# A change to a kernel

A Trainium2 kernel in raw Bass for eight cores. Each change is traced through the code before it is run; then its result is given, and at the end why.

## The inputs

From the reference program:

~~~python
D_MODEL = 1024
BATCH = 8
SEQ = 2048
DEPTH = 1
DEC_BATCH = 128
DEC_SEQ = 1
GLA_HEADS = 4
GLA_DK = 128
GLA_DV = 256
GLA_RANK = 16
GLA_TAU = 16.0
HGRN_HEADS = 8
HGRN_EXPAND = 128
HGRN_DV = 128
CHUNK = 64
DEEPNORM_ALPHA = (2.0 * DEPTH) ** 0.25
DEEPNORM_BETA = (8.0 * DEPTH) ** -0.25
NORM_EPS = 1e-5
GLA_K = GLA_HEADS * GLA_DK
GLA_V = GLA_HEADS * GLA_DV
HGRN_K = HGRN_HEADS * HGRN_EXPAND
HGRN_V = HGRN_HEADS * HGRN_DV
SPLITS = (GLA_K, GLA_K, GLA_V, GLA_V, GLA_RANK, HGRN_K, HGRN_K, HGRN_V, HGRN_V, D_MODEL, D_MODEL)
IN_DIM = int(sum(SPLITS))
SPLIT_POINTS = [int(s) for s in np.cumsum(SPLITS)[:-1]]
def setup_inputs(seed: int = 0) -> dict:
    key = jax.random.key(seed)
    ks = jax.random.split(key, 16)
    f32 = jnp.float32
    nrm = lambda k, shape, s: (jax.random.normal(k, shape, f32) * s)
    return {
        "x_prompt": nrm(ks[0], (BATCH, SEQ, D_MODEL), 1.0),
        "x_sample": nrm(ks[1], (DEC_BATCH, DEC_SEQ, D_MODEL), 1.0),
        "state_gla": nrm(ks[2], (DEPTH, DEC_BATCH, GLA_HEADS, GLA_DK, GLA_DV), 1.0),
        "state_hgrn": nrm(ks[3], (DEPTH, DEC_BATCH, HGRN_HEADS, HGRN_EXPAND, HGRN_DV), 0.5),
        "w_in": nrm(ks[4], (DEPTH, D_MODEL, IN_DIM), D_MODEL ** -0.5),
        "w_gate_lr": nrm(ks[5], (DEPTH, GLA_RANK, GLA_K), GLA_RANK ** -0.5),
        "b_gate_lr": nrm(ks[6], (DEPTH, GLA_K), 0.1),
        "gla_norm_g": 1.0 + nrm(ks[7], (DEPTH, GLA_HEADS, GLA_DV), 0.02),
        "w_br_gla": nrm(ks[8], (DEPTH, GLA_V, D_MODEL), DEEPNORM_BETA * GLA_V ** -0.5),
        "hgrn_lb_param": nrm(ks[9], (DEPTH + 1, HGRN_K), 0.1),
        "hgrn_norm_g": 1.0 + nrm(ks[10], (DEPTH, HGRN_HEADS, HGRN_DV), 0.02),
        "w_br_hgrn": nrm(ks[11], (DEPTH, HGRN_V, D_MODEL), DEEPNORM_BETA * HGRN_V ** -0.5),
        "w_out": nrm(ks[12], (DEPTH, D_MODEL, D_MODEL), DEEPNORM_BETA * D_MODEL ** -0.5),
        "ln_g": 1.0 + nrm(ks[13], (DEPTH, D_MODEL), 0.02),
        "ln_b": nrm(ks[14], (DEPTH, D_MODEL), 0.02),
    }
~~~

## The kernel

This version passes the check below. Parts that the changes do not touch are left out, as marked.

~~~python
import numpy as np
import concourse.bass as bass
import concourse.mybir as mybir
from concourse.bass_utils import run_bass_kernel_spmd
F32 = mybir.dt.float32
BF16 = mybir.dt.bfloat16
AF = mybir.ActivationFunctionType
ALU = mybir.AluOpType
NCORES = 8
D = 1024
T = 2048
NS = 16
TT = T + NS
NBLK = 4
BLK = 512
# ... lines 16 to 24 left out
QSC = 128.0 ** -0.5
# ... lines 26 to 31 left out
    def up(self, *tag, by=1):
        self.n += by
        self.events[tag] = self.n
        return by
    def at(self, *tag):
        return 1 if self.known is None else self.known[tag]
# ... lines 38 to 40 left out
        self.gla = self.u < 4
        self.nh = 1 if self.gla else 2
# ... lines 43 to 51 left out
    def i(self, h):
        return self.s % 2 if self.gla else h
# ... lines 54 to 60 left out
    def alloc(self, name, shape, dtype):
        size = 2 if dtype == BF16 else 4
        for s in shape[1:]:
            size *= s
        size = (size + 63) // 64 * 64
        assert self.cur + size <= self.top, (name, self.cur, size, self.top)
        t = self.nc.alloc_sbuf_tensor_at(name, list(shape), dtype, offset=self.cur)
        self.cur += size
        return t
def build_program(known):
# ... lines 71 to 91 left out
    R = nc.alloc_psum_tensor("R", [128, 2048], F32)
    O = nc.alloc_psum_tensor("O", [128, 1024], F32)
    X = nc.alloc_psum_tensor("X", [128, 1024], F32)
    sb = SBAlloc(nc)
# ... lines 96 to 99 left out
    ident_b = sb.alloc("identb", [128, 128], BF16)
    U4 = sb.alloc("U4", [128, 4, 128], BF16)
# ... lines 102 to 113 left out
    one_t = sb.alloc("one_t", [128, 1], F32)
    eps2 = sb.alloc("eps2", [128, 1], F32)
    warm = sb.alloc("warm", [128, 64], F32)
# ... lines 117 to 129 left out
    sq = [sb.alloc(f"sq{i}", [128, 512], F32) for i in range(2)]
    g = [sb.alloc(f"g{i}", [128, 512], F32) for i in range(2)]
    region3 = sb.cur
    sb.cur = region
    wga = sb.alloc("wga", [128, 8, 16], BF16)
    wlr = sb.alloc("wlr", [16, 512], BF16)
    gaT = sb.alloc("gaT", [16, TT], BF16)
    assert sb.cur <= region2 + 4096
# ... lines 138 to 144 stand in the diff
    G = [sb.alloc(f"G{i}", [128, 2, 512], F32) for i in range(2)]
    P = sb.alloc("P", [128, 4, 256], F32)
    Sbf = [sb.alloc(f"Sbf{i}", [128, 4, 256], BF16) for i in range(2)]
# ... lines 148 to 156 left out
    sb.cur = region
# ... lines 158 to 171 left out
    sb.cur = (nc.sbuf_base + 63) // 64 * 64 + 8 * TT * 2 + 16 * TT * 2
    xt = [sb.alloc(f"xt{i}", [128, D], F32) for i in range(8)]
    sigs = {}
    def sig(name):
        sigs[name] = Sig(nc, name, known)
        return sigs[name]
    steps = [Step(s) for s in range(32)]
# ... lines 179 to 184 left out
    ld_c = sig("ld_c")
    ld_lbp, ld_wga, ld_wlr, ld_gc = sig("ld_lbp"), sig("ld_wga"), sig("ld_wlr"), sig("ld_gc")
    ld_x = [sig(f"ld_x{b}") for b in range(5)]
    ld_x0 = [sig(f"ld_x0_{j}") for j in range(4)]
    ld_w = [[sig(f"ld_w{i}_{j}") for j in range(4)] for i in range(2)]
    ld_S0 = [sig(f"ld_S0{i}") for i in range(2)]
# ... lines 191 to 196 stand in the diff
    st_y = [sig(f"st_y{i}") for i in range(8)]
    const_pool, const_dve, lb_act = sig("const_pool"), sig("const_dve"), sig("lb_act")
    fill_done, mm1_done, u_done = sig("fill_done"), sig("mm1_done"), sig("u_done")
    o_done, ssq_done, smp_done = sig("o_done"), sig("ssq_done"), sig("smp_done")
    f1_done, f2_done = sig("f1_done"), sig("f2_done")
# ... lines 202 to 208 stand in the diff
    mrg_dve, z_dve, ln_dve = sig("mrg_dve"), sig("z_dve"), sig("ln_dve")
    ebl_pool, qe_pool, conv_pool = sig("ebl_pool"), sig("qe_pool"), sig("conv_pool")
    t1_pool, s0b_pool, fin_pool = sig("t1_pool"), sig("s0b_pool"), sig("fin_pool")
    mt_pool, y_pool = sig("mt_pool"), sig("y_pool")
    ring = []
    bank_of = {}
    def group_step(k):
        return 4 * (k // 4) + 2 + k % 4
    def sp_program(e):
        e.dma_start(out=fin[:, 128:256], in_=wga_d).then_inc(ld_wga.s, ld_wga.up(by=16))
        e.dma_start(out=P[0:16, 0:2, :].rearrange("p c t -> p (c t)"), in_=wlr_d).then_inc(ld_wlr.s, ld_wlr.up(by=16))
        e.dma_start(out=negb[:], in_=bgl_d).then_inc(ld_c.s, ld_c.up(by=16))
# ... lines 221 to 235 stand in the diff
                u = k // 4
                e.wait_ge(fin_pool.s, fin_pool.at(u, 0 if u < 4 else 1))
                e.dma_start(out=pf_d[u], in_=fin[:]).then_inc(st_fin.s, st_fin.up(u, by=16))
            if k + 2 < 32:
                e.wait_ge(st_S0[sl].s, st_S0[sl].at(k))
                e.wait_ge(s0b_pool.s, s0b_pool.at(k))
                sp_load(e, k + 2)
# ... lines 243 to 248 left out
        e.dma_start(out=lng[:], in_=lng_d).then_inc(ld_lng.s, ld_lng.up(by=16))
        e.dma_start(out=lnb[:], in_=lnb_d).then_inc(ld_lnb.s, ld_lnb.up(by=16))
# ... lines 251 to 256 left out
        for ti in range(ntile):
# ... lines 258 to 261 left out
            e.wait_ge(y_pool.s, y_pool.at(ti))
            e.dma_start(out=y_d[r0:r0 + m, :], in_=xt[ti % 8][0:m, :]).then_inc(
# ... lines 264 to 269 stand in the diff
    def sp_rows(e, k):
        u, r = k // 4, 4 * (k % 4)
        p = u % 2
        nk = 128 if u < 4 else 256
        if k > 0:
            e.wait_ge(smp_done.s, smp_done.at("out", k - 1, 1))
        e.wait_ge(s_dve.s, s_dve.at("kt", u))
        e.dma_start(out=krow[:, :, 0:nk], in_=s_kt[p][r:r + 4, 0:nk]).then_inc(ld_kr.s, ld_kr.up(k, by=16))
        e.dma_start(out=vrow[:], in_=s_v[p][r:r + 4, :]).then_inc(ld_vr.s, ld_vr.up(k, by=16))
# ... lines 279 to 285 left out
    def pool_program(e):
# ... lines 287 to 301 left out
        e.affine_select(out=U4[:], in_=U4[:], pattern=[[0, 4], [1, 128]], compare_op=ALU.is_ge, fill=0.0,
                        base=0, channel_multiplier=-1).then_inc(const_pool.s, const_pool.up("U4"))
        e.wait_ge(const_pool.s, const_pool.at("m1"))
        e.memset(msk[:, :, 0:1], 0.0).then_inc(const_pool.s, const_pool.up("msk"))
        for b in range(1, 4):
            e.dma_start(out=xT[:, :, b * BLK:(b + 1) * BLK],
                        in_=xb_d[b].rearrange("p (c t) -> p c t", c=8)).then_inc(ld_x[b].s, ld_x[b].up(by=16))
        pool_ebl(e, steps[0], 0)
        for s in range(NSTEP + 1):
            st = steps[s] if s < NSTEP else None
            p = steps[s - 1] if s > 0 else None
            if st is not None and st.u < 7:
                for j in ((0, 1), (2,), (3,), ())[st.b]:
                    if j < (3 if st.u + 1 < 4 else 4):
                        if st.u > 0:
                            e.wait_ge(fill_done.s, fill_done.at("v", 4 * st.u - 1, 1))
                        pool_weights(e, st.u + 1, j)
            elif st is not None and st.b < 2:
                e.wait_ge(fill_done.s, fill_done.at("v", 27, 1))
                pool_fw(e, st.b)
            elif st is None:
# ... lines 323 to 328 stand in the diff
            if st is not None and st.gla:
                if s + 1 < 16:
# ... lines 331 to 355 stand in the diff
                mt_pool.s, mt_pool.up(k))
            if k in last_of and items[k][0] < 4:
# ... lines 358 to 372 left out
    def pool_t1(e, p):
        for j in range(2):
            e.wait_ge(rstd_act.s, rstd_act.at(p.s, "r"))
            e.tensor_tensor(G[p.w2][:, j, :], G[p.w2][:, j, :], rst[:, 0 if p.gla else j, :], op=ALU.mult).then_inc(
                t1_pool.s, t1_pool.up(p.s, j))
# ... lines 378 to 385 left out
    def pool_ebl(e, st, h):
        e.wait_ge(gate_act.s, gate_act.at(st.s, h, "E"))
        e.tensor_copy(EbL[st.s % 4][h][:], Eb[st.i(h)][:, :, 127]).then_inc(ebl_pool.s, ebl_pool.up(st.s, h))
# ... lines 389 to 402 left out
    def pool_samples(e, s):
        for k in range(32):
            if group_step(k) == s:
                pool_copy(e, k)
# ... lines 407 to 411 left out
    def pe_bank(e, key, reader, *tag):
        n = len(ring)
        if n >= 4:
            before, before_tag = ring[n - 4]
            e.wait_ge(before.s, before.at(*before_tag))
# ... lines 417 to 433 stand in the diff
        bank = pe_bank(e, ("ga", 0), ga_act, 0)
        e.wait_ge(const_dve.s, const_dve.at("wga"))
        for c in range(8):
            if c % 2 == 0:
                e.wait_ge(ld_x0[c // 2].s, ld_x0[c // 2].at())
            mm = e.matmul(bank[0:16, :], lhsT=wga[:, c, :], rhs=xT[:, c, 0:BLK], start=(c == 0), stop=(c == 7))
            if c % 2 == 1 and c < 7:
                pe_zeros(e, 8)
        mm.then_inc(fill_done.s, fill_done.up("ga", 0))
        e.wait_ge(const_dve.s, const_dve.at("wlr"))
# ... lines 444 to 450 stand in the diff
            if st.gla:
                pe_gla(e, st, p)
# ... lines 453 to 460 left out
    def pe_gla(e, st, p):
# ... lines 462 to 488 left out
        if p is not None:
            pe_output(e, p, 0)
        pe_v(e, st, 1)
        pe_late(e, s)
        if p is not None:
            pe_ssq(e, p)
    def pe_hgrn(e, st, p):
        s = st.s
# ... lines 497 to 518 stand in the diff
        n = BLK if b < 4 else NS
        bank = pe_bank(e, ("ga", b), ga_act, b)
        for c in range(8):
            mm = e.matmul(bank[0:16, 0:n], lhsT=wga[:, c, :], rhs=xT[:, c, b * BLK:b * BLK + n], start=(c == 0),
                          stop=(c == 7))
        mm.then_inc(fill_done.s, fill_done.up("ga", b))
    def pe_a(e, st):
        bank = pe_bank(e, ("a", st.s), gate_act, st.s, 0, "x")
        e.wait_ge(ga_act.s, ga_act.at(st.b))
        e.matmul(bank, lhsT=wlr[:, st.u * 128:(st.u + 1) * 128], rhs=gaT[:, st.t0:st.t0 + BLK], start=True,
                 stop=True).then_inc(fill_done.s, fill_done.up("a", st.s))
# ... lines 530 to 532 left out
    def pe_fm(e, st, name, h):
        if name == "f":
            base, width, reader, tag = st.wf, 256, gate_act, (st.s, h, "tanh")
        elif name == "r":
            base, width, reader, tag = st.wr, 256, silu_act, (st.s, "r", h)
        elif name == "k":
            base, width, reader, tag = st.wk, 128, ke_dve, (st.s, 0)
        elif st.gla:
            base, width, reader, tag = st.wq, 128, qe_dve, (st.s, 0)
        else:
            base, width, reader, tag = st.wq, 256, silu_act, (st.s, "q", h)
        if h == 0 and name != "k":
            pe_wait_weights(e, st, base)
        bank = pe_bank(e, (name, st.s, h), reader, *tag)
        for c in range(8):
            col = base + c * width + h * 128
            mm = e.matmul(bank, lhsT=wu[st.slot][:, col:col + 128], rhs=xT[:, c, st.t0:st.t0 + BLK], start=(c == 0),
                          stop=(c == 7))
        mm.then_inc(fill_done.s, fill_done.up(name, st.s, h))
    def pe_v(e, st, i):
        if i == 0:
            pe_wait_weights(e, st, st.wv)
        bank = pe_bank(e, ("v", st.s, i), v_dve, st.s, i)
        for j in range(2):
            for c in range(8):
                t0 = st.t0 + (2 * i + j) * 128
                mm = e.matmul(bank[:, j * 256:(j + 1) * 256], lhsT=xT[:, c, t0:t0 + 128],
                              rhs=wu[st.slot][:, st.wv + c * 256:st.wv + (c + 1) * 256], start=(c == 0), stop=(c == 7))
        mm.then_inc(fill_done.s, fill_done.up("v", st.s, i))
    def pe_mm1(e, p, h):
        i = p.i(h)
        e.wait_ge(ke_dve.s, ke_dve.at(p.s, h))
        if p.gla:
# ... lines 566 to 579 stand in the diff
                e.wait_ge(rstd_act.s, rstd_act.at(p.s - 1, "ln"))
        for c in range(4):
            x0 = c * 256 if p.gla else h * 512 + c * 128
            e.matmul(X[:, x0:x0 + p.dv], lhsT=kd[i][:, c, :], rhs=vbf[p.w2][:, c, vs], start=True, stop=True).then_inc(
                u_done.s, u_done.up(p.s, h, c))
    def pe_output(e, p, h):
        i = p.i(h)
        e.wait_ge(mask_dve.s, mask_dve.at(p.s, h))
        for j in (range(2) if p.gla else (h,)):
            e.wait_ge(conv_pool.s, conv_pool.at(p.s, j))
            if p.s > 0:
                e.wait_ge(on_dve.s, on_dve.at(p.s - 1, j))
            for c in range(4):
                out = O[:, j * 512 + c * 128:j * 512 + (c + 1) * 128]
                first = p.b == 0 and c == 0
                mm = e.matmul(out, lhsT=vbf[p.w2][:, c, j * 128:(j + 1) * 128], rhs=ATb[i][:, c, :], start=True,
                              stop=first)
# ... lines 597 to 603 stand in the diff
        if p.gla:
            e.matmul(X[:, 0:512], lhsT=ones_g[:], rhs=sqr[:, 0, :], start=True, stop=False)
            mm = e.matmul(X[:, 0:512], lhsT=ones_g[:], rhs=sqr[:, 1, :], start=False, stop=True)
        else:
            e.matmul(X[:, 0:512], lhsT=ones_h[:], rhs=sqr[:, 0, :], start=True, stop=True)
            e.wait_ge(sq_act.s, sq_act.at(p.s, 1))
            mm = e.matmul(X[:, 512:1024], lhsT=ones_h[:], rhs=sqr[:, 1, :], start=True, stop=True)
        mm.then_inc(ssq_done.s, ssq_done.up(p.s))
    def pe_early(e, s):
        for k in range(32):
            if group_step(k) == s - 1:
                pe_readout(e, k)
    def pe_mid(e, s):
        st = steps[s]
        for k in range(32):
            if group_step(k) == s:
                pe_outer(e, k)
        if st.b == 0:
            pe_sample(e, st.u)
# ... lines 623 to 629 stand in the diff
        bank = pe_bank(e, ("smp", u), s_dve, "v", u)
        w = wu[st.slot]
        if st.gla:
# ... lines 633 to 648 left out
        for c in range(8):
            mm = e.matmul(bank[0:NS, 256:512], lhsT=xT[:, c, T:TT], rhs=w[:, st.wv + c * 256:st.wv + (c + 1) * 256],
                          start=(c == 0), stop=(c == 7))
        mm.then_inc(smp_done.s, smp_done.up("p", u))
    def pe_keys(e, u):
        p = u % 2
        e.wait_ge(s_dve.s, s_dve.at("kb", u))
        bank = pe_bank(e, ("kt", u), s_dve, "kt", u)
# ... lines 657 to 677 left out
    def pe_readout(e, k):
        u = k // 4
        p = u % 2
        e.wait_ge(s0b_pool.s, s0b_pool.at(k))
        bank = pe_bank(e, ("ro", k), so_dve, k)
        for n in range(4):
            for j in range(2):
                q = 4 * (k % 4) + n
                mm = e.matmul(bank[:, j * 4 + n:j * 4 + n + 1], lhsT=S0b[:, n, j * 128:(j + 1) * 128],
                              rhs=s_qb[p][:, 0 if u < 4 else j, q:q + 1], start=True, stop=True)
        mm.then_inc(smp_done.s, smp_done.up("ro", k))
    def pe_sample_ssq(e, u):
        e.wait_ge(s_act.s, s_act.at("sq", u))
        bank = pe_bank(e, ("ssq", u), s_act, "ln", u)
        if u < 4:
            e.matmul(bank[:, 0:NS], lhsT=ones_g[:], rhs=s_sq[:, 0, :], start=True, stop=False)
            mm = e.matmul(bank[:, 0:NS], lhsT=ones_g[:], rhs=s_sq[:, 1, :], start=False, stop=True)
        else:
            mm = e.matmul(bank[:, 0:2 * NS], lhsT=ones_h[:], rhs=s_sq[:].rearrange("p j t -> p (j t)"), start=True,
                          stop=True)
        mm.then_inc(smp_done.s, smp_done.up("ssq", u))
    def pe_merge(e):
        p = steps[31]
        for k, (dc, b) in enumerate(items):
            t0, n = tb[b], tb[b + 1] - tb[b]
            if b == 0:
                e.wait_ge(ld_fw[dc % 4].s, ld_fw[dc % 4].at(dc))
            for i in range(4):
# ... lines 706 to 714 stand in the diff
                elif k == 2 and i == 0:
                    pe_ssq(e, p)
                    pe_readout(e, 30)
                    pe_outer(e, 31)
                elif k == 3 and i == 0:
                    pe_readout(e, 31)
                elif k == 4 and i == 0:
                    pe_sample_ssq(e, 7)
                w0 = (dc % 2) * 4096 + i * 1024
                w = wu[(dc % 4) // 2]
                if i < 2:
                    bank = pe_bank(e, ("mg", k, i), th_act, k, i)
                else:
                    bank = pe_bank(e, ("mg", k, i), mrg_dve, k, i - 2)
                    if k == 6 and i == 2:
                        e.wait_ge(on_dve.s, on_dve.at(31, 1))
                    elif k == 8 and i == 2:
                        e.wait_ge(son_dve.s, son_dve.at(7, 1))
                for c in range(8):
# ... lines 734 to 737 left out
                    mm = e.matmul(bank[:, 0:n], lhsT=w[:, w0 + c * 128:w0 + (c + 1) * 128], rhs=rhs, start=(c == 0),
                                  stop=(c == 7))
                mm.then_inc(f1_done.s, f1_done.up(k, i))
    def pe_final(e):
        e.wait_ge(ld_wo.s, ld_wo.at())
        for ti in range(ntile):
            r0 = ti * 128
            m = min(128, TT - r0)
            bank = (O, X)[ti % 2]
# ... lines 747 to 749 left out
            for hh in range(2):
                for c in range(8):
                    mm = e.matmul(bank[0:m, hh * 512:(hh + 1) * 512], lhsT=mT[:, c, r0:r0 + m],
                                  rhs=wo[:, c, hh * 512:(hh + 1) * 512], start=(c == 0), stop=(c == 7))
            mm.then_inc(f2_done.s, f2_done.up(ti))
    def act_program(e):
# ... lines 756 to 762 left out
        for s in range(NSTEP):
            st = steps[s]
            p = steps[s - 1] if s > 0 else None
            if st.gla:
# ... lines 767 to 773 left out
                e.activation(out=warm[:, 2 * s:2 * s + 1], in_=one_t[:], func=AF.Exp).then_inc(warm_act.s, warm_act.up(s, "exp"))
# ... lines 775 to 778 left out
                elif p is not None:
                    act_squares(e, p)
                if p is not None:
                    act_rstd(e, p)
                act_sample_second(e, s)
            else:
                for h in range(2):
                    e.wait_ge(fill_done.s, fill_done.at("f", s, h))
                    if s > 16:
# ... lines 788 to 811 stand in the diff
                    e.activation(out=Eb[h][:].rearrange("p c t -> p (c t)"), in_=g[h][:], func=AF.Exp).then_inc(
# ... lines 813 to 821 stand in the diff
            x = xt[ti % 8]
            r = rs2[ti % 4]
            e.wait_ge(ln_dve.s, ln_dve.at(ti, "mean"))
            if ti > 0:
                e.wait_ge(norm_act.s, norm_act.at(ti - 1, "sq"))
            e.activation(out=sqj[0:m, :], in_=x[0:m, :], func=AF.Square, bias=nm[ti % 4][0:m, :],
                         accum_out=vs2[ti % 4][0:m, :]).then_inc(norm_act.s, norm_act.up(ti, "sq"))
            e.wait_ge(norm_act.s, norm_act.at(ti, "sq"))
# ... lines 830 to 848 left out
    def act_silu_r(e, st, j):
        e.wait_ge(fill_done.s, fill_done.at("r", st.s, j))
        if st.s >= 2:
            e.wait_ge(on_dve.s, on_dve.at(st.s - 2, j))
        e.activation(out=G[st.w2][:, j, :], in_=bank_of["r", st.s, j], func=AF.Silu).then_inc(
            silu_act.s, silu_act.up(st.s, "r", j))
# ... lines 855 to 874 left out
    def act_squares(e, p):
        e.wait_ge(o_done.s, o_done.at(p.s, 1))
        e.activation(out=sqr[:].rearrange("p j t -> p (j t)"), in_=O[:], func=AF.Square).then_inc(
            sq_act.s, sq_act.up(p.s, 0))
    def act_square(e, p, h):
        e.wait_ge(o_done.s, o_done.at(p.s, h))
        e.activation(out=sqr[:, h, :], in_=O[:, h * 512:(h + 1) * 512], func=AF.Square).then_inc(
            sq_act.s, sq_act.up(p.s, h))
    def act_rstd(e, p):
        n = 512 if p.gla else 1024
        r = rst[:].rearrange("p j t -> p (j t)")[:, 0:n]
        e.wait_ge(ssq_done.s, ssq_done.at(p.s))
        if p.s > 0:
            e.wait_ge(t1_pool.s, t1_pool.at(p.s - 1, 1))
        e.activation(out=r, in_=X[:, 0:n], func=AF.Ln, scale=1.0, bias=eps_t[:]).then_inc(
            rstd_act.s, rstd_act.up(p.s, "ln"))
        e.wait_ge(rstd_act.s, rstd_act.at(p.s, "ln"))
        e.activation(out=r, in_=r, func=AF.Exp, scale=-0.5).then_inc(rstd_act.s, rstd_act.up(p.s, "r"))
    def act_sample_first(e, s):
        if s % 4 == 1:
            u = s // 4
            raw = sraw[u % 2]
            e.wait_ge(s_dve.s, s_dve.at("raw", u))
            if u < 4:
                e.activation(out=raw[:, 0:32], in_=raw[:, 0:32], func=AF.Silu).then_inc(s_act.s, s_act.up("silu", u))
            else:
                e.activation(out=raw[:, 0:32], in_=raw[:, 0:32], func=AF.Tanh, scale=-0.5).then_inc(
                    s_act.s, s_act.up("tanh", u))
                e.activation(out=raw[:, 32:96], in_=raw[:, 32:96], func=AF.Silu).then_inc(
                    s_act.s, s_act.up("silu", u))
        if s % 4 == 2 and s >= 6:
            act_sample_square(e, (s - 6) // 4)
# ... lines 907 to 909 left out
    def act_sample_second(e, s):
        if s % 4 == 1:
            u = s // 4
            raw, ee = sraw[u % 2], s_e[u % 2]
            if u < 4:
# ... lines 915 to 917 left out
                e.activation(out=ee[:, 0, :], in_=ee[:, 0, :], func=AF.Ln, scale=1.0, bias=one_t[:]).then_inc(
# ... lines 919 to 922 left out
            else:
                e.wait_ge(s_act.s, s_act.at("tanh", u))
                for h in range(2):
                    hd = 2 * (u - 4) + h
                    e.activation(out=ee[:, h, :], in_=raw[:, h * NS:(h + 1) * NS], func=AF.Ln,
                                 scale=nc1[:, hd:hd + 1], bias=c2[:, hd:hd + 1]).then_inc(
# ... lines 929 to 935 stand in the diff
        e.wait_ge(smp_done.s, smp_done.at("ssq", u))
        if u > 0:
            e.wait_ge(s_dve.s, s_dve.at("t", u - 1))
        e.activation(out=s_rs[:, 0:n, :].rearrange("p j t -> p (j t)"), in_=bank_of["ssq", u][:, 0:n * NS],
                     func=AF.Ln, scale=1.0, bias=eps_t[:]).then_inc(s_act.s, s_act.up("ln", u))
        e.wait_ge(s_act.s, s_act.at("ln", u))
        e.activation(out=s_rs[:, 0:n, :], in_=s_rs[:, 0:n, :], func=AF.Exp, scale=-0.5).then_inc(
            s_act.s, s_act.up("r", u))
    def act_merge(e):
# ... lines 945 to 950 stand in the diff
                e.wait_ge(f1_done.s, f1_done.at(k, i))
                if i == 0 and k >= 2:
                    e.wait_ge(mrg_dve.s, mrg_dve.at(k - 2, 0))
                elif i == 1 and k >= 2:
                    e.wait_ge(mt_pool.s, mt_pool.at(k - 2))
                e.activation(out=(tha, thb)[i][k % 2][:, 0:n], in_=bank_of["mg", k, i][:, 0:n], func=AF.Tanh,
                             scale=0.5).then_inc(th_act.s, th_act.up(k, i))
# ... lines 958 to 966 stand in the diff
        e.memset(eps_t[:], EPS).then_inc(const_dve.s, const_dve.up("eps"))
        e.memset(one_t[:], 1.0).then_inc(const_dve.s, const_dve.up("one"))
        e.memset(eps2[:], EPS / (ALPHA * ALPHA)).then_inc(const_dve.s, const_dve.up("eps2"))
        e.memset(ATb[0][:], 0.0).then_inc(const_dve.s, const_dve.up("zero"))
        e.wait_ge(ld_wga.s, ld_wga.at())
        e.tensor_copy(wga[:].rearrange("p c t -> p (c t)"), fin[:, 128:256]).then_inc(const_dve.s, const_dve.up("wga"))
        e.wait_ge(ld_wlr.s, ld_wlr.at())
        e.tensor_copy(wlr[:], P[0:16, 0:2, :].rearrange("p c t -> p (c t)")).then_inc(
            const_dve.s, const_dve.up("wlr"))
        e.wait_ge(ld_c.s, ld_c.at())
        e.tensor_scalar(negb[:], negb[:], -1.0, None, op0=ALU.mult).then_inc(const_dve.s, const_dve.up("negb"))
# ... lines 978 to 981 left out
        e.tensor_tensor(c2[:], lbp[:, 0:8], lbp[:, 8:16], op=ALU.subtract).then_inc(
            const_dve.s, const_dve.up("lbdiff"))
        e.wait_ge(lb_act.s, lb_act.at("th"))
        e.tensor_scalar(c1[:], c0[:], -0.25, 0.25, op0=ALU.mult, op1=ALU.add).then_inc(
            const_dve.s, const_dve.up("c1"))
        e.tensor_scalar(nc1[:], c0[:], 0.25, -0.25, op0=ALU.mult, op1=ALU.add).then_inc(
            const_dve.s, const_dve.up("nc1"))
        e.tensor_scalar(c2[:], c0[:], 0.25, 0.75, op0=ALU.mult, op1=ALU.add).then_inc(
# ... lines 990 to 999 stand in the diff
        for s in range(NSTEP):
            st = steps[s]
            p = steps[s - 1] if s > 0 else None
            pp = steps[s - 2] if s > 1 else None
            if s == 1:
                dve_masked(e, p, 0)
                dve_state(e, p, 0)
                dve_scan(e, st, 0)
# ... lines 1008 to 1011 left out
            if st.gla:
# ... lines 1013 to 1019 left out
                dve_mid(e, s)
                if 0 < s and s + 1 < 16:
                    dve_scan(e, steps[s + 1], 0)
                dve_small(e, s)
                dve_v(e, st, 0)
# ... lines 1025 to 1070 stand in the diff
        for c in range(4):
            x0 = c * 256 if p.gla else h * 512 + c * 128
            add = X[:, x0:x0 + p.dv]
            e.wait_ge(u_done.s, u_done.at(p.s, h, c // 2 * 2 + 1 if p.gla else 3))
            if c == 0 and p.b == 0:
                e.tensor_copy(P[:, 0, vs], add).then_inc(st_dve.s, st_dve.up(p.s, h, 0))
                continue
            if c > 0:
                e.wait_ge(st_dve.s, st_dve.at(p.s, h, c - 1))
                decay = EbL[p.s % 4][h][:, c - 1:c]
            else:
                e.wait_ge(st_dve.s, st_dve.at(p.s - 1, h, 3))
# ... lines 1083 to 1085 left out
    def dve_scan(e, st, h):
        i = st.i(h)
        e.wait_ge(gate_act.s, gate_act.at(st.s, h, "ln"))
        e.tensor_tensor_scan(g[i][:], msk[:].rearrange("p c t -> p (c t)"), g[i][:], 0.0, op0=ALU.mult,
                             op1=ALU.add).then_inc(scan_dve.s, scan_dve.up(st.s, h))
    def dve_v(e, st, i):
        e.wait_ge(fill_done.s, fill_done.at("v", st.s, i))
        e.tensor_copy(vbf[st.w2][:, 2 * i:2 * i + 2, :].rearrange("p c t -> p (c t)"),
                      bank_of["v", st.s, i]).then_inc(v_dve.s, v_dve.up(st.s, i))
    def dve_on(e, p, j):
        vc = p.vc0 + j
        e.wait_ge(t1_pool.s, t1_pool.at(p.s, j))
        e.scalar_tensor_tensor(onT[:, vc, p.t0:p.t0 + BLK], O[:, j * 512:(j + 1) * 512], gcol[:, vc:vc + 1],
                               G[p.w2][:, j, :], op0=ALU.mult, op1=ALU.mult).then_inc(on_dve.s, on_dve.up(p.s, j))
# ... lines 1100 to 1103 left out
    def dve_mid(e, s):
        for k in range(32):
            if group_step(k) == s:
                dve_update(e, k)
        if s % 4 == 0:
            u = s // 4
            raw = sraw[u % 2]
            n = 80 if u < 4 else 96
            e.wait_ge(smp_done.s, smp_done.at("p", u))
# ... lines 1113 to 1118 stand in the diff
        raw, kb, qb = sraw[u % 2], s_kb[u % 2], s_qb[u % 2]
        if u < 4:
            e.wait_ge(s_dve.s, s_dve.at("raw", u))
            e.tensor_scalar(qb[:, 0, :], raw[:, 48:64], QSC, None, op0=ALU.mult).then_inc(
                s_dve.s, s_dve.up("qb", u))
            e.tensor_copy(kb[:, 0, :], raw[:, 64:80]).then_inc(s_dve.s, s_dve.up("kb", u))
        else:
            e.wait_ge(s_act.s, s_act.at("silu", u))
            e.tensor_copy(qb[:].rearrange("p j t -> p (j t)"), raw[:, 32:64]).then_inc(s_dve.s, s_dve.up("qb", u))
            for h in range(2):
                hd = 2 * (u - 4) + h
                e.tensor_scalar(kb[:, h, :], raw[:, h * NS:(h + 1) * NS], c1[:, hd:hd + 1], c1[:, hd:hd + 1],
                                op0=ALU.mult, op1=ALU.add).then_inc(
                    s_dve.s, s_dve.up("kb", u) if h == 1 else s_dve.up("kb0", u))
    def dve_late(e, s):
        if s % 4 != 1:
            return
        u = s // 4
        nk = 128 if u < 4 else 256
        e.wait_ge(smp_done.s, smp_done.at("kt", u))
        e.tensor_copy(s_kt[u % 2][:, 0:nk], bank_of["kt", u][0:NS, 0:nk]).then_inc(s_dve.s, s_dve.up("kt", u))
    def dve_update(e, k):
        u = k // 4
        S = S0[k % 2]
# ... lines 1143 to 1157 left out
    def dve_readout(e, k):
        u = k // 4
        r = 4 * (k % 4)
        e.wait_ge(smp_done.s, smp_done.at("ro", k))
        e.tensor_copy(so[u % 2][:, :, r:r + 4],
                      bank_of["ro", k][:, 0:8].rearrange("p (j n) -> p j n", n=4)).then_inc(so_dve.s, so_dve.up(k))
    def dve_sample_on(e, u):
# ... lines 1165 to 1170 left out
        for j in range(2):
            sl = slice(r0 + j * NS, r0 + (j + 1) * NS)
            e.tensor_tensor(s_t[:, j, :], raw[:, sl], s_rs[:, 0 if u < 4 else j, :], op=ALU.mult).then_inc(
                s_dve.s, s_dve.up("t", u) if j == 1 else s_dve.up("t0", u))
        e.wait_ge(s_dve.s, s_dve.at("t", u))
        for j in range(2):
            e.scalar_tensor_tensor(onT[:, vc0 + j, T:TT], o[:, j, :], gcol[:, vc0 + j:vc0 + j + 1], s_t[:, j, :],
                                   op0=ALU.mult, op1=ALU.mult).then_inc(son_dve.s, son_dve.up(u, j))
    def dve_merge(e):
# ... lines 1180 to 1200 stand in the diff
            if k >= 2:
                e.wait_ge(mt_pool.s, mt_pool.at(k - 2))
            e.scalar_tensor_tensor(m1[k % 2][:, 0:n], tha[k % 2][:, 0:n], 1.0, bank_of["mg", k, 2][:, 0:n], op0=ALU.add,
                                   op1=ALU.mult).then_inc(mrg_dve.s, mrg_dve.up(k, 0))
            e.wait_ge(f1_done.s, f1_done.at(k, 3))
            e.wait_ge(th_act.s, th_act.at(k, 1))
            e.scalar_tensor_tensor(thb[k % 2][:, 0:n], thb[k % 2][:, 0:n], 1.0, bank_of["mg", k, 3][:, 0:n], op0=ALU.add,
                                   op1=ALU.mult).then_inc(mrg_dve.s, mrg_dve.up(k, 1))
# ... lines 1209 to 1314 left out
~~~

## The check

Each version is built for the chip and then run in the instruction-level simulator with its race detector on. The run must end, and the outputs must be finite and agree with the reference within bounds. A version can fail by a data race, a semaphore race, a deadlock, NaN or inf, wrong values, a read of memory that it has not written, or a refusal by the build. The simulator fills memory that was never written with NaN and refuses most reads of bytes that still belong to an earlier tile.

## Change 1, to the kernel above

~~~diff
--- before.py
+++ after.py
@@ -138,7 +138,7 @@
     sb.cur = region3
     Eb = [sb.alloc(f"Eb{i}", [128, 4, 128], F32) for i in range(2)]
     keT = [sb.alloc(f"keT{i}", [128, 4, 128], BF16) for i in range(2)]
-    QI = [sb.alloc(f"QI{i}", [128, 4, 256], BF16) for i in range(2)]
+    QI = [sb.alloc(f"QI{i}", [128, 4, 128], BF16) for i in range(2)]
     ATb = [sb.alloc(f"ATb{i}", [128, 4, 128], BF16) for i in range(2)]
     kd = [sb.alloc(f"kd{i}", [128, 4, 128], BF16) for i in range(2)]
     vbf = [sb.alloc(f"vbf{i}", [128, 4, 256], BF16) for i in range(2)]
@@ -191,6 +191,7 @@
     st_S0 = [sig(f"st_S0{i}") for i in range(2)]
     ld_kr, ld_vr = sig("ld_kr"), sig("ld_vr")
     st_fin = sig("st_fin")
+    kd_dma = [sig(f"kd_dma{i}") for i in range(2)]
     ld_fw = [sig(f"ld_fw{i}") for i in range(4)]
     ld_wo, ld_lng, ld_lnb = sig("ld_wo"), sig("ld_lng"), sig("ld_lnb")
     ld_xt = [sig(f"ld_xt{i}") for i in range(8)]
@@ -202,7 +203,7 @@
     ga_act, silu_act, gate_act = sig("ga_act"), sig("silu_act"), sig("gate_act")
     sq_act, rstd_act, s_act = sig("sq_act"), sig("rstd_act"), sig("s_act")
     th_act, norm_act, warm_act = sig("th_act"), sig("norm_act"), sig("warm_act")
-    mask_dve, kd_dve, st_dve = sig("mask_dve"), sig("kd_dve"), sig("st_dve")
+    mask_dve, st_dve = sig("mask_dve"), sig("st_dve")
     v_dve, scan_dve, ke_dve = sig("v_dve"), sig("scan_dve"), sig("ke_dve")
     qe_dve, on_dve, s_dve = sig("qe_dve"), sig("on_dve"), sig("s_dve")
     s0_dve, so_dve, son_dve = sig("s0_dve"), sig("so_dve"), sig("son_dve")
@@ -221,15 +222,26 @@
         e.dma_start(out=fin[:, 0:128], in_=xs_d).then_inc(ld_x[4].s, ld_x[4].up(by=16))
         e.dma_start(out=lbp[:], in_=lbp_d).then_inc(ld_lbp.s, ld_lbp.up(by=16))
         e.dma_start(out=gcol[:], in_=ng_d).then_inc(ld_gc.s, ld_gc.up(by=16))
-        e.wait_ge(fill_done.s, fill_done.at("k", 1, 0))
-        for k in range(2):
-            sp_load(e, k)
-        sp_rows(e, 0)
-        for k in range(32):
+        for s in range(34):
+            if s < 16:
+                sp_keys(e, steps[s], 0)
+            elif s < 32 and s % 4 != 1:
+                for h in range(2):
+                    sp_keys(e, steps[s], h)
+            if s == 1:
+                for k in range(2):
+                    sp_load(e, k)
+                sp_rows(e, 0)
+            k = s - 2
+            if k < 0:
+                continue
             sl = k % 2
             e.wait_ge(s0_dve.s, s0_dve.at(k, 3))
             e.dma_start(out=s1_d[k // 4, :, 4 * (k % 4):4 * (k % 4) + 4, :], in_=S0[sl][:]).then_inc(
                 st_S0[sl].s, st_S0[sl].up(k, by=16))
+            if 16 <= s < 32 and s % 4 == 1:
+                for h in range(2):
+                    sp_keys(e, steps[s], h)
             if k + 1 < 32:
                 sp_rows(e, k + 1)
             if k % 4 == 2:
@@ -264,6 +276,17 @@
                 st_y[ti % 8].s, st_y[ti % 8].up(ti, by=16))
         for i in range(8):
             e.wait_ge(st_y[i].s, st_y[i].at(ntile - 1 - (ntile - 1 - i) % 8))
+    def sp_keys(e, st, h):
+        s, i = st.s, st.i(h)
+        e.wait_ge(ke_dve.s, ke_dve.at(s, h))
+        if s > 16:
+            e.wait_ge(u_done.s, u_done.at(s - 1, h, 3))
+        elif s == 16:
+            e.wait_ge(u_done.s, u_done.at(14 + h, 0, 3))
+        elif s >= 2:
+            e.wait_ge(u_done.s, u_done.at(s - 2, 0, 3))
+        e.dma_start_transpose(out=kd[i][:], in_=keT[i][:].rearrange("p c t -> p (c t)")).then_inc(
+            kd_dma[i].s, kd_dma[i].up(s, h, by=16))
     def sp_load(e, k):
         e.dma_start(out=S0[k % 2][:], in_=s0_d[k // 4, :, 4 * (k % 4):4 * (k % 4) + 4, :]).then_inc(
             ld_S0[k % 2].s, ld_S0[k % 2].up(k, by=16))
@@ -323,6 +346,13 @@
                 e.wait_ge(fill_done.s, fill_done.at("v", 31, 1))
                 pool_fw(e, 2)
                 pool_fw(e, 3)
+            if st is not None and not st.gla:
+                if s > 16:
+                    pool_t1(e, steps[s - 2])
+                for h in range(2):
+                    pool_ebl(e, st, h)
+            elif st is None:
+                pool_t1(e, steps[30])
             if p is not None:
                 for h in range(p.nh):
                     pool_conv(e, p, h)
@@ -331,25 +361,27 @@
                     pool_ebl(e, steps[s + 1], 0)
                 pool_samples(e, s)
             elif st is not None:
-                pool_samples(e, s)
                 for h in range(2):
-                    pool_ebl(e, st, h)
-                    e.wait_ge(gate_act.s, gate_act.at(s, h, "E"))
+                    e.wait_ge(silu_act.s, silu_act.at(s, "q", h))
                     if p is not None and s > 16:
                         e.wait_ge(o_done.s, o_done.at(s - 1, h))
                     elif s == 16:
                         e.wait_ge(o_done.s, o_done.at(s - 1, 1))
-                    e.tensor_tensor(QI[h][:, :, 0:128], sq[h][:].rearrange("p (c t) -> p c t", t=128), Eb[h][:],
+                    e.tensor_tensor(QI[h][:], sq[h][:].rearrange("p (c t) -> p c t", t=128), Eb[h][:],
                                     op=ALU.mult).then_inc(qe_pool.s, qe_pool.up(s, h))
+                pool_samples(e, s)
             else:
                 pool_copy(e, 30)
-            if p is not None and st is not None:
+            if p is not None and st is not None and st.gla:
                 pool_t1(e, p)
         for k, (dc, b) in enumerate(items):
             t0, n = tb[b], tb[b + 1] - tb[b]
             if k == 2:
                 pool_copy(e, 31)
+                e.wait_ge(o_done.s, o_done.at(31, 1))
+            elif k == 5:
                 pool_t1(e, steps[31])
+            elif k == 10:
                 e.wait_ge(on_dve.s, on_dve.at(31, 1))
             e.wait_ge(mrg_dve.s, mrg_dve.at(k, 1))
             e.tensor_tensor(mT[:, dc, t0:t0 + n], m1[k % 2][:, 0:n], thb[k % 2][:, 0:n], op=ALU.add).then_inc(
@@ -417,17 +449,6 @@
         ring.append((reader, tag))
         bank_of[key] = R[:, n % 4 * 512:(n % 4 + 1) * 512]
         return bank_of[key]
-    def pe_pair(e, key, reader, *tag):
-        if len(ring) % 2:
-            ring.append(ring[-4])
-        n = len(ring)
-        for i in range(2):
-            if n >= 4:
-                before, before_tag = ring[n - 4 + i]
-                e.wait_ge(before.s, before.at(*before_tag))
-        ring.extend([(reader, tag)] * 2)
-        bank_of[key] = R[:, n % 4 * 512:(n % 4 + 2) * 512].rearrange("p (c t) -> p c t", t=256)
-        return bank_of[key]
     def pe_program(e):
         e.wait_ge(const_dve.s, const_dve.at("zero"))
         pe_zeros(e, 14)
@@ -444,7 +465,7 @@
         pe_a(e, steps[0])
         pe_zeros(e, 8)
         e.wait_ge(const_pool.s, const_pool.at("oh"))
-        e.wait_ge(const_dve.s, const_dve.at("qi", 1))
+        e.wait_ge(const_dve.s, const_dve.at("identb"))
         for s in range(NSTEP):
             st = steps[s]
             p = steps[s - 1] if s > 0 else None
@@ -497,22 +518,22 @@
         pe_fm(e, st, "f", 0)
         pe_fm(e, st, "f", 1)
         pe_mm1(e, p, 0)
-        pe_fm(e, st, "q", 0)
+        pe_v(e, st, 0)
         if p.nh == 2:
             pe_mm1(e, p, 1)
+        if s % 4 == 3:
+            pe_sample_ssq(e, (s - 7) // 4)
+        pe_v(e, st, 1)
         pe_early(e, s)
-        pe_update(e, p, 0)
+        pe_fm(e, st, "q", 0)
+        for h in range(p.nh):
+            pe_update(e, p, h)
         pe_fm(e, st, "q", 1)
-        if p.nh == 2:
-            pe_update(e, p, 1)
         pe_fm(e, st, "r", 0)
-        pe_output(e, p, 0)
+        for h in range(p.nh):
+            pe_output(e, p, h)
+        pe_mid(e, s)
         pe_fm(e, st, "r", 1)
-        pe_mid(e, s)
-        if p.nh == 2:
-            pe_output(e, p, 1)
-        pe_v(e, st, 0)
-        pe_v(e, st, 1)
         pe_late(e, s)
         pe_ssq(e, p)
     def pe_ga(e, b):
@@ -566,14 +587,15 @@
             e.wait_ge(qe_dve.s, qe_dve.at(p.s, 0))
         else:
             e.wait_ge(qe_pool.s, qe_pool.at(p.s, h))
-        bank = pe_pair(e, ("m", p.s, h), kd_dve, p.s, h)
+        bank = pe_bank(e, ("m", p.s, h), mask_dve, p.s, h)
         for c in range(4):
-            mm = e.matmul(bank[:, c, :], lhsT=keT[i][:, c, :], rhs=QI[i][:, c, :], start=True, stop=True)
+            mm = e.matmul(bank[:, c * 128:(c + 1) * 128], lhsT=keT[i][:, c, :], rhs=QI[i][:, c, :], start=True,
+                          stop=True)
         mm.then_inc(mm1_done.s, mm1_done.up(p.s, h))
     def pe_update(e, p, h):
         i = p.i(h)
         vs = p.vs(h)
-        e.wait_ge(kd_dve.s, kd_dve.at(p.s, h))
+        e.wait_ge(kd_dma[i].s, kd_dma[i].at(p.s, h))
         if h == 0:
             e.wait_ge(v_dve.s, v_dve.at(p.s, 1))
             if p.s > 0:
@@ -597,7 +619,7 @@
                 if not first:
                     prev = Sbf[1 - p.w2][:, 3, j * 128:(j + 1) * 128] if c == 0 else Sbf[p.w2][:, c - 1,
                                                                                                j * 128:(j + 1) * 128]
-                    mm = e.matmul(out, lhsT=prev, rhs=QI[i][:, c, 0:128], start=False, stop=True)
+                    mm = e.matmul(out, lhsT=prev, rhs=QI[i][:, c, :], start=False, stop=True)
             mm.then_inc(o_done.s, o_done.up(p.s, j))
     def pe_ssq(e, p):
         e.wait_ge(sq_act.s, sq_act.at(p.s, 0))
@@ -623,7 +645,7 @@
     def pe_late(e, s):
         if s % 4 == 1:
             pe_keys(e, s // 4)
-        if s % 4 == 2 and s >= 6:
+        if s < 16 and s % 4 == 2 and s >= 6:
             pe_sample_ssq(e, (s - 6) // 4)
     def pe_sample(e, u):
         st = steps[4 * u]
@@ -706,9 +728,9 @@
                 if k == 0 and i < 2:
                     pe_mm1(e, p, i)
                 elif k == 0 and i == 2:
-                    pe_readout(e, 29)
                     pe_update(e, p, 0)
                     pe_update(e, p, 1)
+                    pe_readout(e, 29)
                     pe_outer(e, 30)
                 elif k == 1 and i in (1, 2):
                     pe_output(e, p, i - 1)
@@ -788,24 +810,17 @@
                         e.wait_ge(ke_dve.s, ke_dve.at(s - 1, h))
                     e.activation(out=th[h][:], in_=bank_of["f", s, h], func=AF.Tanh, scale=-0.5).then_inc(
                         gate_act.s, gate_act.up(s, h, "tanh"))
-                for h in range(2):
-                    e.wait_ge(fill_done.s, fill_done.at("q", s, h))
-                    e.activation(out=sq[h][:], in_=bank_of["q", s, h], func=AF.Silu).then_inc(
-                        silu_act.s, silu_act.up(s, "q", h))
-                act_silu_r(e, st, 0)
-                if not p.gla:
-                    act_square(e, p, 0)
-                act_silu_r(e, st, 1)
-                act_sample_first(e, s)
+                if s % 4 == 1:
+                    act_sample_first(e, s)
                 for h in range(2):
                     hd = st.hd + h
                     e.wait_ge(gate_act.s, gate_act.at(s, h, "tanh"))
                     e.activation(out=g[h][:], in_=th[h][:], func=AF.Ln, scale=nc1[:, hd:hd + 1],
                                  bias=c2[:, hd:hd + 1]).then_inc(gate_act.s, gate_act.up(s, h, "ln"))
-                if p.gla:
-                    act_squares(e, p)
-                else:
-                    act_square(e, p, 1)
+                if s > 16:
+                    act_rstd(e, steps[s - 2])
+                if s % 4 == 3:
+                    act_sample_rstd(e, (s - 7) // 4)
                 for h in range(2):
                     hd = st.hd + h
                     e.wait_ge(scan_dve.s, scan_dve.at(s, h))
@@ -813,9 +828,25 @@
                         gate_act.s, gate_act.up(s, h, "E"))
                     e.activation(out=g[h][:], in_=g[h][:], func=AF.Exp, scale=-1.0, bias=lc1[:, hd:hd + 1]).then_inc(
                         gate_act.s, gate_act.up(s, h, "I"))
-                act_rstd(e, p)
                 act_sample_second(e, s)
-            e.activation(out=warm[:, 2 * s + 1:2 * s + 2], in_=one_t[:], func=AF.Silu).then_inc(warm_act.s, warm_act.up(s, "silu"))
+                e.activation(out=warm[:, 2 * s:2 * s + 1], in_=one_t[:], func=AF.Silu).then_inc(
+                    warm_act.s, warm_act.up(s, "silu"))
+                for h in range(2):
+                    e.wait_ge(fill_done.s, fill_done.at("q", s, h))
+                    e.activation(out=sq[h][:], in_=bank_of["q", s, h], func=AF.Silu).then_inc(
+                        silu_act.s, silu_act.up(s, "q", h))
+                act_silu_r(e, st, 0)
+                if p.gla:
+                    act_squares(e, p)
+                else:
+                    act_square(e, p, 0)
+                    act_square(e, p, 1)
+                if s % 4 == 2:
+                    act_sample_first(e, s)
+                act_silu_r(e, st, 1)
+            if st.gla:
+                e.activation(out=warm[:, 2 * s + 1:2 * s + 2], in_=one_t[:], func=AF.Silu).then_inc(
+                    warm_act.s, warm_act.up(s, "silu"))
         act_merge(e)
         for ti in range(ntile):
             m = min(128, TT - ti * 128)
@@ -929,7 +960,7 @@
                         s_act.s, s_act.up("e2", u, h))
                 e.wait_ge(s_act.s, s_act.at("e2", u, 1))
                 e.activation(out=ee[:], in_=ee[:], func=AF.Exp).then_inc(s_act.s, s_act.up("e", u))
-        if s % 4 == 2 and s >= 6:
+        if s < 16 and s % 4 == 2 and s >= 6:
             act_sample_rstd(e, (s - 6) // 4)
     def act_sample_rstd(e, u):
         n = 1 if u < 4 else 2
@@ -945,6 +976,7 @@
         p = steps[31]
         e.wait_ge(ke_dve.s, ke_dve.at(31, 1))
         e.wait_ge(qe_pool.s, qe_pool.at(31, 1))
+        act_rstd(e, steps[30])
         for k, (dc, b) in enumerate(items):
             n = tb[b + 1] - tb[b]
             for i in range(2):
@@ -958,9 +990,8 @@
             if k == 1:
                 act_square(e, p, 0)
                 act_square(e, p, 1)
-            elif k == 2:
+            elif k == 4:
                 act_rstd(e, p)
-            elif k == 3:
                 act_sample_square(e, 7)
                 act_sample_rstd(e, 7)
     def dve_program(e):
@@ -990,10 +1021,6 @@
             const_dve.s, const_dve.up("lb"))
         e.wait_ge(const_pool.s, const_pool.at("ident"))
         e.tensor_copy(ident_b[:], ident_f[:]).then_inc(const_dve.s, const_dve.up("identb"))
-        e.wait_ge(const_dve.s, const_dve.at("identb"))
-        for i in range(2):
-            e.tensor_copy(QI[i][:, :, 128:256], ident_b[:].unsqueeze(1).broadcast_to([128, 4, 128])).then_inc(
-                const_dve.s, const_dve.up("qi", i))
         e.wait_ge(const_pool.s, const_pool.at("msk"))
         e.wait_ge(ld_gc.s, ld_gc.at())
         dve_scan(e, steps[0], 0)
@@ -1025,46 +1052,49 @@
                 dve_v(e, st, 1)
                 dve_late(e, s)
             else:
+                dve_v(e, st, 0)
                 if p.nh == 2:
                     dve_masked(e, p, 1)
+                dve_scan(e, st, 0)
+                dve_v(e, st, 1)
+                dve_scan(e, st, 1)
                 dve_early(e, s)
                 for h in range(2):
                     if h < p.nh:
                         dve_state(e, p, h)
                     dve_on(e, pp, h)
-                dve_mid(e, s)
-                dve_small(e, s)
-                dve_scan(e, st, 0)
-                dve_v(e, st, 0)
-                dve_scan(e, st, 1)
-                dve_v(e, st, 1)
-                dve_late(e, s)
                 for h in range(2):
                     e.wait_ge(gate_act.s, gate_act.at(s, h, "I"))
+                    if s > 16:
+                        e.wait_ge(kd_dma[h].s, kd_dma[h].at(s - 1, h))
+                    else:
+                        e.wait_ge(kd_dma[h].s, kd_dma[h].at(14 + h, 0))
                     e.scalar_tensor_tensor(keT[h][:].rearrange("p c t -> p (c t)"), th[h][:], 1.0, g[h][:], op0=ALU.add,
                                            op1=ALU.mult).then_inc(ke_dve.s, ke_dve.up(s, h))
-            if s % 4 == 2 and s >= 6:
-                dve_sample_on(e, (s - 6) // 4)
+                dve_small(e, s)
+                dve_mid(e, s)
+                dve_late(e, s)
         dve_merge(e)
         dve_final(e)
     def dve_gla_query(e, st):
         s, i = st.s, st.i(0)
         e.wait_ge(fill_done.s, fill_done.at("q", s, 0))
         e.wait_ge(gate_act.s, gate_act.at(s, 0, "E"))
-        e.scalar_tensor_tensor(QI[i][:, :, 0:128], bank_of["q", s, 0].rearrange("p (c t) -> p c t", t=128), QSC,
+        e.scalar_tensor_tensor(QI[i][:], bank_of["q", s, 0].rearrange("p (c t) -> p c t", t=128), QSC,
                                Eb[i][:], op0=ALU.mult, op1=ALU.mult).then_inc(qe_dve.s, qe_dve.up(s, 0))
     def dve_gla_key(e, st):
         s, i = st.s, st.i(0)
         e.wait_ge(fill_done.s, fill_done.at("k", s, 0))
         e.wait_ge(gate_act.s, gate_act.at(s, 0, "I"))
+        if s >= 2:
+            e.wait_ge(kd_dma[i].s, kd_dma[i].at(s - 2, 0))
         e.tensor_tensor(keT[i][:].rearrange("p c t -> p (c t)"), bank_of["k", s, 0], g[i][:], op=ALU.mult).then_inc(
             ke_dve.s, ke_dve.up(s, 0))
     def dve_masked(e, p, h):
         i = p.i(h)
         e.wait_ge(mm1_done.s, mm1_done.at(p.s, h))
-        m = bank_of["m", p.s, h]
-        e.tensor_tensor(ATb[i][:], m[:, :, 0:128], U4[:], op=ALU.mult).then_inc(mask_dve.s, mask_dve.up(p.s, h))
-        e.tensor_copy(kd[i][:], m[:, :, 128:256]).then_inc(kd_dve.s, kd_dve.up(p.s, h))
+        m = bank_of["m", p.s, h].rearrange("p (c t) -> p c t", t=128)
+        e.tensor_tensor(ATb[i][:], m, U4[:], op=ALU.mult).then_inc(mask_dve.s, mask_dve.up(p.s, h))
     def dve_state(e, p, h):
         vs = p.vs(h)
         e.wait_ge(ebl_pool.s, ebl_pool.at(p.s, h))
@@ -1113,6 +1143,8 @@
             e.tensor_copy(raw[:, 0:n], bank_of["smp", u][:, 0:n]).then_inc(s_dve.s, s_dve.up("raw", u))
             e.tensor_copy(s_v[u % 2][:], bank_of["smp", u][0:NS, 256:512]).then_inc(s_dve.s, s_dve.up("v", u))
     def dve_small(e, s):
+        if s % 4 == 3 and s >= 7:
+            dve_sample_on(e, (s - 7) // 4)
         if s % 4 != 1:
             return
         u = s // 4
@@ -1180,21 +1212,21 @@
         p = steps[31]
         dve_masked(e, p, 0)
         dve_masked(e, p, 1)
-        dve_readout(e, 29)
         for h in range(2):
             dve_state(e, p, h)
             dve_on(e, steps[30], h)
+        dve_readout(e, 29)
         dve_update(e, 30)
         for k, (dc, b) in enumerate(items):
             n = tb[b + 1] - tb[b]
             if k == 2:
                 dve_readout(e, 30)
                 dve_update(e, 31)
+            elif k == 3:
+                dve_readout(e, 31)
+            elif k == 6:
                 for j in range(2):
                     dve_on(e, p, j)
-            elif k == 3:
-                dve_readout(e, 31)
-            elif k == 5:
                 dve_sample_on(e, 7)
             e.wait_ge(f1_done.s, f1_done.at(k, 2))
             e.wait_ge(th_act.s, th_act.at(k, 0))
~~~

### Trace

1. Hunks in order.
- `QI` shrinks to `[128, 4, 128]`.
- `kd_dma[0..1]` are added and `kd_dve` is dropped.
- SP loop runs `s` 0..33, with `sp_keys` doing `dma_start_transpose` from `keT[i]` into `kd[i]`.
- Pool: `pool_t1` for HGRN steps is delayed by one, QI waits `silu_act` "q", `pool_samples` moves after it; in the merge `pool_t1(31)` goes from k=2 to k=5, and the `on_dve` wait to k=10.
- PE: `pe_pair` is removed, mm1 uses one bank with reader `mask_dve`, HGRN order is rearranged, and in HGRN steps the late `pe_sample_ssq` moves to `s % 4 == 3`.
- PE merge, k=0: `pe_readout(29)` goes after the two updates.
- ACT: HGRN order is Ln, rstd(s-2), E/I, silu q, silu r, squares; `act_merge` begins with rstd(30); rstd(31) goes k=2 to k=4, sample square/rstd of unit 7 goes k=3 to k=4.
- DVE: the identity copies into QI go, the order changes, `dve_sample_on` moves to `s % 4 == 3`, merge `dve_on(31)` and `dve_sample_on(7)` go to k=6.

2. Is the transpose legal? `keT[i]` flattens to 128 x 512 bf16, and `kd[i]` is 128 x 4 x 128 bf16 in SBUF. It is issued from SP. The Trainium skill's DMA page asks for HWDGE, a 2-byte dtype, a partition count that is a multiple of 16 and an SBUF destination; all four hold. That page warns about two transposing streams in flight; every printed transpose comes from SP, so there is one stream. Whether the output dims land as `kd[t, c, d]` rests on the builder and nothing printed contradicts it.

3. Are `keT` and `kd` guarded? The `kd` rewrite: `sp_keys` waits `u_done.at(s - 2, 0, 3)` in GLA steps, `u_done.at(14 + h, 0, 3)` at 16, `u_done.at(s - 1, h, 3)` later. For s=16 slot 0 was last read by update(14) and slot 1 by update(15), which matches. The `keT` rewrite: DVE waits `kd_dma[i].at(s - 2, 0)`, or `at(s - 1, h)`, and at 16 `at(14 + h, 0)`. The matmul read of `keT` is covered because `dve_masked(p, h)` waits `mm1_done` earlier on DVE. Ordered.

4. Can SP stall the steps? Trip s=0: only keys(0). s=1: keys(1), loads 0 and 1, then rows(0), which waits `s_dve` "kt" 0 from step 1's `dve_late`. Keys(1) waits `ke_dve(1)`, behind `fill_done` "k" 1, so the removed wait is still implied. Trip s=17: SP waits `s0_dve.at(15, 3)`, then keys(17). DVE makes ke(17) before `dve_mid(17)`, and update(15) needs rows(15), issued at s=16. Trip s=32: k=30 needs no keys. No cycle appears here.

5. Does HGRN reordering lose a write-after-read order? E(s) overwrites `Eb[h]`, read by Pool QI(s-1). E waits `scan_dve(s, h)`; scan 0 follows `dve_masked(p, 1)`, which waits `mm1_done(p, 1)`, which followed `qe_pool(p, 0)` and `(p, 1)`. The same chain covers `sq`. Ln(s) into `g[h]` follows the tanh, which waits `ke_dve.at(s - 1, h)` for s>16. At s=16 the reader is `dve_gla_key(15)`; part of the ring order in `pe_gla` is left out, so this place stays unresolved.

6. X and `rst`: rstd(s-2) Ln reads X before `pe_update(s-1)`, whose wait is `rstd_act.at(p.s - 1, "ln")`. ACT reaches that Ln after f-based work only, so no cycle. `rst` is rewritten after `t1_pool.at(p.s - 1, 1)`. `G[st.w2]` is rewritten after `on_dve.at(st.s - 2, j)`. These hold.

7. PE ring, step s: f0 f1 m0 v0 m1 v1 ro q0 q1 r0 out r1. q0 waits the v0 reader, q1 the m1 mask, r0 the v1 reader; each reader sits early on DVE. On s=19, ssq(3) waits the square issued in ACT step 18, and ACT's rstd(3) comes in step 19 before E. On s=31, u=6 likewise. These advance.

8. Merge start. ACT: rstd(30) needs ssq(30), issued at the end of PE step 31. PE k=0 then does mm1, update(31), ro 29, outer 30. DVE does masked, state, on(30), readout 29, update 30. Same order on both, so it goes on. k=2: PE does `pe_ssq(31)`, ro 30, outer 31; the squares come from ACT at k=1.

9. Merge k=3 and k=4, the moved square. Who issues `s_act` "sq" 7, and when? ACT code at iteration k: first the loop `for i in range(2)` with `e.wait_ge(f1_done.s, f1_done.at(k, i))`, then the tail chain `if k == 1 ... elif k == 4: act_rstd(e, p)`, `act_sample_square(e, 7)`, `act_sample_rstd(e, 7)`. So the square follows the waits `f1_done.at(4, 0)` and `f1_done.at(4, 1)`.

10. Who raises `f1_done(4, 0)`? PE at k=4, i=0 meets `elif k == 4 and i == 0: pe_sample_ssq(e, 7)`, a branch outside every hunk, hence still at 4. That function opens with `e.wait_ge(s_act.s, s_act.at("sq", u))` with u=7. Only after it do the matmuls of (4, 0) run and `mm.then_inc(f1_done.s, f1_done.up(k, i))` fire. In the old code ACT issued the square at the tail of k=3, one iteration ahead.

11. Could another increment meet the PE wait? `at("sq", 7)` is the running count at that square in ACT's program order; the printed `s_act` increments all come from ACT, and those of unit 7's ln and r follow the square. The count cannot be reached early. Could ACT run the square before its earlier wait? The Trainium skill's PSUM page calls the ScalarE queue strict FIFO, so it cannot. TensorE may pull weight loads ahead, yet its matmuls remain in program order, and the ssq matmul sits behind the wait. PE waits for ACT's square; ACT waits for PE's (4, 0). The cycle is closed on every schedule.

12. Remaining merge places. Pool `t1(31)` at k=5 needs rstd(31), which ACT issues in the k=4 tail, behind the cycle. DVE `dve_on(31)` at k=6 comes before `f1_done.at(6, 2)`, and PE waits `on_dve.at(31, 1)` there; that pair alone would be consistent. The fault is the k=4 pair only.

13. Weighing. The GLA to HGRN handover of `g` at s=16 is a possible race on lines left out. The PE/ACT cycle at merge iteration 4 is certain from printed lines. The forecast is a hang there.

Verdict before the run: it deadlocks (chance of passing: 4 in 100).

### Result

The version failed with a data race.

~~~text
RaceCondition: Single-core race (core 0)
WRITE(wu1_46) without proper synchronization with prior op READ(wu1_46) which is PE instruction #4126, but this WRITE is only synchronized with PE instructions through #4125. The current op is SDMA packets on SWDGE queue 0 (qPoolDynamic) engines 0,1,2,3,4,5,6,7,8,9,10,11,12,13,14,15 (#38 on engine 0).
Prior Instruction I-5267 :  PE Matmult out=[dt.float32@R_set+1024:[[2048, 128], [1, 512]]] in=[dt.bfloat16@xT_43_set+1536:[[16512, 128], [1, 512]], dt.bfloat16@wu1_46_set+4224:[[8192, 128], [1, 128]]] start_tensor_calc=True stop_tensor_calc=False tile_size=(128, 128) tile_position=(0, 0) 
Current Instruction I-8320 :  PL DMACopy out=[dt.bfloat16@wu1_46_set+4096:[[8192, 128], [1, 4096]]] in=[dt.float32@fw_set+1572864:[[4096, 128], [1, 4096]]] queue=qPoolDynamic mode=Copy oob_is_err=True cce_op=AluOpType.bypass single_packet=False ant_dge_precooked=False  update:S[ld_fw3]+=16
~~~

## Trying a fix

Pool's copy writes `wu1` from column 4096, 4096 wide: `pool_fw(e, 3)`. The unordered PE read starts at 4224 = 4096 + 128 with `xT` at 1536, so it is an h = 1 projection of step 31, most likely r, c = 0. Pool waits `fill_done.at("v", 31, 1)`. The change put q and r behind `pe_v`. Pool's step 31 waits cover q through `silu_act`, but nothing covers `pe_fm(e, st, "r", 1)`, now the last weight read. The wait must name that fill. The waits on "v" of 27 and of HGRN steps `4 * st.u - 1` carry the same slip; for GLA, "v" stays. Step 11's cycle is real and hidden behind this race: `pe_sample_ssq(e, 7)` must move to k = 5, after ACT's k = 4 square.

~~~diff
--- before.py
+++ after.py
@@ -338,11 +338,11 @@
                     if j < (3 if st.u + 1 < 4 else 4):
                         if st.u > 0:
-                            e.wait_ge(fill_done.s, fill_done.at("v", 4 * st.u - 1, 1))
+                            e.wait_ge(fill_done.s, fill_done.at("v" if st.u < 5 else "r", 4 * st.u - 1, 1))
                         pool_weights(e, st.u + 1, j)
             elif st is not None and st.b < 2:
-                e.wait_ge(fill_done.s, fill_done.at("v", 27, 1))
+                e.wait_ge(fill_done.s, fill_done.at("r", 27, 1))
                 pool_fw(e, st.b)
             elif st is None:
-                e.wait_ge(fill_done.s, fill_done.at("v", 31, 1))
+                e.wait_ge(fill_done.s, fill_done.at("r", 31, 1))
                 pool_fw(e, 2)
                 pool_fw(e, 3)
@@ -741,5 +741,5 @@
                 elif k == 3 and i == 0:
                     pe_readout(e, 31)
-                elif k == 4 and i == 0:
+                elif k == 5 and i == 0:
                     pe_sample_ssq(e, 7)
                 w0 = (dc % 2) * 4096 + i * 1024
~~~

Each HGRN weight slot is now refilled only after its last projection. PE raises these counts without needing the following Pool step, so no new cycle appears. At k = 5 the sample sum's bank waits `th_act` of (4, 0), which ACT issues before its k = 4 tail; the tail then supplies the square and PE answers it. The remaining risk is tile overlap in the merge, where left-out addresses meet the later `on_dve` wait. Chance of passing: 77 in 100.

The patched version passed the check.

The pass confirms that race and cycle are gone; nothing was run on a chip. "must move to k = 5" is too strong: issuing ACT's square of unit 7 at k = 3 also breaks the cycle. No run tested a hunk alone. The "r" waits for 27 and `4 * st.u - 1` may add more order than needed, since later Pool waits cover part of them; the column bases are left out. Given up: that sum starts one merge iteration later.

## Why change 1 failed

The rule is from the code: `fill_done` grows in PE order, and of PE's own work a count proves only what PE finished up to it. Before the change `pe_v(e, st, 1)` followed both r projections, so the same wait covered them. A chip is exposed too: nothing holds the DMA until the weights are read, so r can multiply by merge weights. How often is not run. The second rule: a wait must not stand before work that its own producer waits for.

The trace in hindsight. No step visited Pool's weight reloads. Step 1 notes "HGRN order is rearranged" and step 7 writes `v1 ro q0 q1 r0 out r1`, which already puts r last, but only ring readers were tested. It was assumed that unedited waits still meant the end of the step.

Steps 9 to 11 hold: the cycle was not run because the race came first. The patched version lacks it, since PE now takes the ssq at k=5, after the fills of k=4 that ACT waits for.

Step 12's "The fault is the k=4 pair only" is false, and step 13 ranked wrongly. Pool issues the fill before any `mt_pool` count; ACT needs `mt_pool.at(0)` at k=2, so the race precedes k=4. Step 7 also omits that on `s % 4 == 3` the ssq takes a bank, shifting q0's wait to m1 and q1's to the ssq's reader, ACT's `s_act` "ln", so "each reader sits early on DVE" is false there. Step 6's "f-based work only" is likewise too strong: on `s % 4 == 1` ACT first runs `act_sample_first`, which waits for `s_dve` "raw" from DVE's step before. Neither slip adds a cycle. Step 1 gives ACT's HGRN order loosely: in the diff the squares stand between `act_silu_r(e, st, 0)` and `act_silu_r(e, st, 1)`, not after both.

To carry over. When a change reorders producers on one engine that share a counting semaphore, list every unedited wait that names one of them as "last reader done" and check that it is still last, especially before a DMA refills a shared weight buffer.
